# A change to a kernel

A Trainium2 kernel in Tile. Each change is traced through the code before it is run; then its result is given, and at the end why.

## The inputs

From the reference program:

~~~python
D_MODEL = 1024
BATCH = 1
SEQ = 128
DEPTH = 1
DEC_BATCH = 1
DEC_SEQ = 2048
PAST_LEN = 128
GRID_W = 64
W_BR = 512
N_BRANCH = 3
H_A = 4
DK = 128
DV = 128
CONV_K = 3
DELTA_CHUNK = 64
G_B = 4
CH_B = W_BR // G_B
CHUNK_B = 128
G_C = 4
CH_C = W_BR // G_C
N_IN = 3 * W_BR + 4 * H_A + 6 * W_BR + N_BRANCH * D_MODEL
EPS = 1e-6
kernel_name = 'hybrid_delta_sgu_fourier_flow_step'
_drawn_inputs = setup_inputs
def setup_inputs(seed: int = 0) -> dict:
    key = jax.random.key(seed)
    ks = jax.random.split(key, 24)
    nrm = lambda k, s: jax.random.normal(k, s, jnp.float32)
    dt = jnp.exp(jax.random.uniform(ks[8], (DEPTH, 2, H_A), jnp.float32) * (np.log(0.1) - np.log(0.001)) + np.log(0.001))
    return {
        'x_prompt': nrm(ks[0], (BATCH, SEQ, D_MODEL)),
        'x_sample': nrm(ks[1], (DEC_BATCH, DEC_SEQ, D_MODEL)),
        'state_delta': 0.5 * nrm(ks[2], (DEC_BATCH, DEPTH, 2, H_A, DK, DV)),
        'c': nrm(ks[3], (DEC_BATCH, D_MODEL)),
        'c_ctx': nrm(ks[4], (D_MODEL,)),
        'ln_g': 1.0 + 0.05 * nrm(ks[5], (DEPTH, D_MODEL)),
        'w_ada': 0.5 * D_MODEL ** -0.5 * nrm(ks[6], (DEPTH, D_MODEL, 3 * D_MODEL)),
        'b_ada': 0.02 * nrm(ks[7], (DEPTH, 3 * D_MODEL)),
        'w_in': D_MODEL ** -0.5 * nrm(ks[9], (DEPTH, D_MODEL, N_IN)),
        'conv_w': CONV_K ** -0.5 * nrm(ks[10], (DEPTH, CONV_K, 3 * W_BR)),
        'a_log': jnp.log(jax.random.uniform(ks[11], (DEPTH, 2, H_A), jnp.float32, 1.0, 16.0)),
        'dt_bias': dt + jnp.log(-jnp.expm1(-dt)),
        'o_norm_g': 1.0 + 0.05 * nrm(ks[12], (DEPTH, DV)),
        'sgu_norm_g': 1.0 + 0.05 * nrm(ks[13], (DEPTH, W_BR)),
        'w_spatial': CHUNK_B ** -0.5 * nrm(ks[14], (DEPTH, G_B, CHUNK_B, CHUNK_B)),
        'b_spatial': 1.0 + 0.02 * nrm(ks[15], (DEPTH, G_B, CHUNK_B)),
        'w_branch': W_BR ** -0.5 * nrm(ks[16], (DEPTH, N_BRANCH, W_BR, D_MODEL)),
        'w_out': D_MODEL ** -0.5 * nrm(ks[17], (DEPTH, D_MODEL, D_MODEL)),
        'final_g': 1.0 + 0.05 * nrm(ks[18], (D_MODEL,)),
    }
def setup_inputs(seed=0):
    import zlib
    import numpy as np
    out = dict(_drawn_inputs(seed))
    spreads = {}
    factors = {'state_delta': 4.312, 'o_norm_g': 8.0, 'sgu_norm_g': 8.0, 'b_spatial': 8.0}
    for name, (base, spread) in spreads.items():
        noise = np.random.default_rng([zlib.crc32(name.encode()), seed]).standard_normal(out[name].shape)
        drawn = base * np.exp(spread * noise) if base else spread * noise
        out[name] = __import__('jax').numpy.asarray(drawn.astype(out[name].dtype))
    for name, factor in factors.items():
        out[name] = (out[name] * factor).astype(out[name].dtype)
    return out
~~~

## The kernel

This version passes the check below. Parts that the changes do not touch are left out, as marked.

~~~python
import math
from contextlib import ExitStack
import numpy as np
import concourse.bass as bass
import concourse.tile as tile
from concourse import mybir
from concourse._compat import with_exitstack
F32 = mybir.dt.float32
F16 = mybir.dt.float16
I32 = mybir.dt.int32
BF16 = mybir.dt.bfloat16
AF = mybir.ActivationFunctionType
ALU = mybir.AluOpType
PSUM = bass.MemoryType.PSUM
DRAM = bass.MemoryType.DRAM
AX = mybir.AxisListType
P = 128
D = 1024
KT = 8
NS = 2048
NP = 128
NTOK = NS + NP
NCH = NTOK // P
H = 4
WB = 512
EPS = 1e-6
C_QKV, C_BD, C_ZA, C_U, C_V, C_ZB, C_XC, C_ZC, C_G = 0, 1536, 1552, 2064, 2576, 3088, 3600, 4112, 4624
QUOTA = 2.0
FS = 4096.0
TBS = [(0, 512), (512, 512), (1024, 512), (1536, 512), (2048, 128)]
_CONSTS = [
    ("ident", P), ("ones", P), ("tri_f", P), ("tri_b", P), ("neg_f", P), ("neg_b", P),
    ("m1f", 2), ("m1b", 2), ("m2f", 1), ("m2b", 1), ("bm", 4),
    ("dft2", P), ("dftcs", 2 * P), ("dftms", P),
    ("rc", P), ("rms", P), ("rmc", P), ("rxa", P), ("rxb", P),
]
_COFF = {}
_n = 0
for _name, _w in _CONSTS:
    _COFF[_name] = (_n, _n + _w)
    _n += _w
_CW = _n
_CF = _COFF["dft2"][0]
def _const_array():
# ... lines 45 to 63 left out
    f = np.zeros((64, 64))
    for n_, (kind, k) in enumerate(planes):
        ang = 2 * np.pi * (c * k % 64) / 64
        f[:, n_] = (np.cos(ang) if kind == "c" else np.sin(ang)) / 8.0
    d2 = np.zeros((P, 64, 2))
    for r in range(2):
# ... lines 70 to 78 left out
    def bd(ms):
        m = np.zeros((P, P))
        for n_, x in enumerate(ms):
            m[n_ * 32:(n_ + 1) * 32, n_ * 32:(n_ + 1) * 32] = x
        return m
    out["rc"] = bd([C32] * 4)
    out["rms"] = bd([-S32] * 4)
    out["rmc"] = bd([-C32] * 4)
    out["rxa"] = bd([C32, -S32, -S32, -S32])
    out["rxb"] = bd([-S32, -C32, -C32, -C32])
    return np.ascontiguousarray(np.concatenate([out[n_] for n_, _ in _CONSTS], 1).astype(np.float32))
class _W:
    pass
@with_exitstack
def hybrid_flow_kernel(ctx: ExitStack, tc: tile.TileContext, x_prompt, x_sample, state_delta, c, c_ctx, ln_g, w_ada,
# ... lines 94 to 96 left out
    V, A, G, PE, SY = nc.vector, nc.scalar, nc.gpsimd, nc.tensor, nc.sync
    uid = [0]
    def nm(s):
        uid[0] += 1
        return f"{s}_{uid[0]}"
    def pool(stack, name, bufs, **kw):
        return stack.enter_context(tc.tile_pool(name=name, bufs=bufs, **kw))
    def sb(pl, shape, tag, dt=F32, bufs=None):
        kw = {} if bufs is None else {"bufs": bufs}
        return pl.tile(list(shape), dt, tag=tag, name=nm(tag), **kw)
    cp = pool(ctx, "cp", 1)
    xnp = pool(ctx, "xnp", 1)
    wp = pool(ctx, "wp", 2)
    drp = pool(ctx, "drp", 1, space=DRAM)
    ps_mm = pool(ctx, "ps_mm", 3, space=PSUM)
    ps_d = pool(ctx, "ps_d", 3, space=PSUM)
    ps_x = pool(ctx, "ps_x", 2, space=PSUM)
    ep = pool(ctx, "ep", 2)
    def bank(pl, shape, tag="b"):
        return pl.tile(list(shape), F32, tag=tag, name=nm(tag))
    def dram(name, shape, dt=F32):
        return drp.tile(list(shape), dt, tag=name, name=name)
    cst = sb(cp, [P, _CF], "cst")
    SY.dma_start(cst, consts[:, 0:_CF])
    K = {n_: cst[:, a:b] for n_, (a, b) in _COFF.items() if b <= _CF}
# ... lines 122 to 126 left out
    def mm(out, l, r, start=True, stop=True):
        PE.matmul(out, l, r, start=start, stop=stop)
    def rsqrt(out, ss, mul, w):
        G.tensor_scalar(out, ss, mul, EPS, ALU.mult, ALU.add)
        G.tensor_tensor(out, out, mhalf.to_broadcast([P, w]), ALU.pow)
    def scales(ss, pl, tag):
        ps = bank(ps_x, [P, 1])
        sb16 = sb(pl, [P, 1], tag + "b", BF16)
        V.tensor_copy(sb16, ss)
        mm(ps, ones16, sb16)
        t = sb(pl, [P, 4], tag)
        V.tensor_copy(t[:, 0:1], ps)
        h = t[:, 3:4].bitcast(I32)
        V.tensor_scalar(h, t[:, 0:1].bitcast(I32), 24, None, ALU.logical_shift_right)
        V.tensor_scalar(t[:, 1:2].bitcast(I32), h, -8388608.0, 204.0 * 8388608, ALU.mult, ALU.add)
        V.tensor_scalar(t[:, 2:3].bitcast(I32), h, 8388608.0, 50.0 * 8388608, ALU.mult, ALU.add)
        return t[:, 1:2], t[:, 2:3]
    def load_w(src, nkt, cols=P, hi=None, lo=None, tag="w", bufs=5):
        w = _W()
        st = sb(wp, [P, nkt, cols], "wst", bufs=2)
        SY.dma_start(st, src.rearrange("(k p) c -> p k c", p=P))
        w.hi = sb(wp, [P, nkt, cols], tag + "hi", F16, bufs=bufs) if hi is None else hi
        w.lo = sb(wp, [P, nkt, cols], tag + "lo", F16, bufs=bufs) if lo is None else lo
        ss = sb(wp, [P, 1], "wss", bufs=4)
        A.activation(w.lo, st, AF.Square, accum_out=ss)
        s, inv = scales(ss, wp, "wsc")
        A.activation(w.hi, st, AF.Copy, scale=s)
        V.scalar_tensor_tensor(w.lo, st, s, w.hi, ALU.mult, ALU.subtract)
        w.inv = sb(wp, [P, 1], "winv", bufs=10)
        V.tensor_mul(w.inv, inv, isx)
        return w
    xh = sb(xnp, [P, KT, NTOK], "xh", F16)
    xl = sb(xnp, [P, KT, NTOK], "xl", F16)
    def gemm_T(ps, w, c0, rh, rl, nkt=KT, start=True, stop=True):
        for k in range(nkt):
            mm(ps, w.hi[:, k, c0:c0 + P], rh[:, k, :], start and k == 0, False)
            mm(ps, w.hi[:, k, c0:c0 + P], rl[:, k, :], False, False)
            mm(ps, w.lo[:, k, c0:c0 + P], rh[:, k, :], False, stop and k == nkt - 1)
    def gemm_N(ps, lh, ll, w, c0, n, nkt=KT):
        for k in range(nkt):
            mm(ps, lh[:, k, :], w.hi[:, k, c0:c0 + n], k == 0, False)
            mm(ps, lh[:, k, :], w.lo[:, k, c0:c0 + n], False, False)
            mm(ps, ll[:, k, :], w.hi[:, k, c0:c0 + n], False, k == nkt - 1)
    w_in_, w_ada_, b_ada_ = w_in[0], w_ada[0], b_ada[0]
    xs_, xp_ = x_sample[0], x_prompt[0]
    def xrows(t0, n):
        return xs_[t0:t0 + n, :] if t0 < NS else xp_[t0 - NS:t0 - NS + n, :]
    wlist = []
# ... lines 175 to 178 left out
        for db in range(KT):
# ... lines 180 to 182 left out
    def fetch(upto):
        while len(wdone) < min(upto, len(wlist)):
            src, nkt, tag, bufs = wlist[len(wdone)]
            wdone.append(load_w(src, nkt, tag=tag, bufs=bufs))
    def getw(n=1, ahead=0):
        i = wnext[0]
        wnext[0] += n
        fetch(i + n + ahead)
        r = wdone[i:i + n]
        return r[0] if n == 1 else r
    def ahead(n):
        fetch(wnext[0] + n)
    class Pace:
        def __init__(self):
            self.gen, self.acc, self.quota = None, 0.0, 1.0
        def start(self, gen, quota):
            self.gen, self.acc, self.quota = gen, 0.0, quota
        def tick(self, us):
            self.acc += us
            while self.gen is not None and self.acc >= self.quota:
                self.acc -= self.quota
                if next(self.gen, 0) == 0:
                    self.gen = None
        def drain(self):
            while self.gen is not None:
                if next(self.gen, 0) == 0:
                    self.gen = None
    pace = Pace()
    NPRM = 65
# ... lines 212 to 235 left out
        st = sb(p0p, [P, KT, 256], "ast", bufs=3)
        SY.dma_start(st, w_ada_[:, blk * 256:(blk + 1) * 256].rearrange("(k p) c -> p k c", p=P))
        ps = bank(ps_d, [2, 256])
# ... lines 239 to 252 left out
    V.tensor_add(bss[:, 2:3], bss[:, 0:1], bss[:, 1:2])
    sx, isx = scales(bss[:, 2:3], cp, "xsc")
    V.tensor_scalar(ms, ms, sx, None, ALU.mult)
    V.tensor_scalar(sh, sh, sx, None, ALU.mult)
    szD = dram("sz", [H, P, NTOK])
    zaw = getw(4)
    for t0, tn in TBS:
        g = 0 if t0 < NS else 1
        nt = tn // P
        xt = sb(p0p, [P, nt, D], "xt")
        SY.dma_start(xt, xrows(t0, tn).rearrange("(j p) d -> p j d", p=P))
        jk = sb(p0p, [P, D], "jk", F16, bufs=1)
        xss = sb(p0p, [P, nt], "xss")
        for j in range(nt):
            A.activation(jk, xt[:, j, :], AF.Square, accum_out=xss[:, j:j + 1])
        rs = sb(p0p, [P, nt], "rs")
        rsqrt(rs, xss, 1.0 / D, nt)
        for j in range(nt):
            V.tensor_scalar(xt[:, j, :], xt[:, j, :], rs[:, j:j + 1], None, ALU.mult)
        for k in range(KT):
# ... lines 273 to 276 left out
            V.tensor_scalar(t, ps, ms[:, k, g:g + 1], sh[:, k, g:g + 1], ALU.mult, ALU.add)
            A.copy(xh[:, k, t0:t0 + tn], t)
            G.tensor_tensor(xl[:, k, t0:t0 + tn], t, xh[:, k, t0:t0 + tn], ALU.subtract)
        for g in range(4):
            ps = bank(ps_mm, [P, tn])
            gemm_T(ps, zaw[g], 0, xh[:, :, t0:t0 + tn], xl[:, :, t0:t0 + tn])
            sg = sb(ep, [P, tn], "sg", bufs=4)
            A.activation(sg, ps, AF.Sigmoid, scale=zaw[g].inv)
            V.scalar_tensor_tensor(sg, ps, zaw[g].inv, sg, ALU.mult, ALU.mult)
            SY.dma_start(szD[g, :, t0:t0 + tn], sg)
    p0.close()
    ahead(2)
    LP = NTOK + 4
    dps = ExitStack()
    dp = pool(dps, "dp", 1, side="right")
    dsh = [P, 2, NCH, H]
    beta, eg, egl, ed, neg = [sb(dp, dsh, n_) for n_ in ("beta", "eg", "egl", "ed", "neg")]
    decD = [dram(f"dec{t}", [P, 2, WB]) for t in range(NCH)]
    qkvD = dram("qkv", [12, P, LP - 2])
    dl = ExitStack()
    dq = pool(dl, "dqa", 1, side="right")
    a1 = ExitStack()
    a1p = pool(a1, "a1p", 2)
    def decays():
        bdw = load_w(w_in_[:, C_BD:C_BD + 16], KT, 16)
# ... lines 302 to 305 left out
        for d in range(2):
            A.activation(beta[:, d], pbv[:, 0, d], AF.Sigmoid, scale=bdw.inv)
        yield 1
        NH = 2 * NCH * H
        dec = sb(a1p, [P, 2, NCH, H], "dec", bufs=1)
        for d in range(2):
            V.tensor_scalar(dec[:, d], pbv[:, 1, d], bdw.inv, None, ALU.mult)
        dtb = sb(a1p, [P, 2, H], "dtb", bufs=1)
        al = sb(a1p, [P, 2, H], "al", bufs=1)
        SY.dma_start(dtb, dt_bias.rearrange("o d h -> o (d h)").to_broadcast([P, 8]).rearrange("p (d h) -> p d h", d=2))
        SY.dma_start(al, a_log.rearrange("o d h -> o (d h)").to_broadcast([P, 8]).rearrange("p (d h) -> p d h", d=2))
        A.activation(al, al, AF.Exp)
        for d in range(2):
            V.tensor_tensor(dec[:, d], dec[:, d], dtb[:, d, :].rearrange("p (o h) -> p o h", o=1).to_broadcast([P, NCH, H]), ALU.add)
        flat = lambda t: t.rearrange("p d c h -> p (d c h)")
        e0 = sb(a1p, [P, NH], "e0", bufs=1)
        V.scalar_tensor_tensor(e0, flat(dec), -1.0, flat(dec), ALU.mult, ALU.max)
        A.activation(e0, e0, AF.Exp, scale=-1.0)
        e1 = sb(a1p, [P, NH], "e1", bufs=1)
        V.tensor_scalar(e1, e0, 1.0, None, ALU.add)
# ... lines 326 to 336 left out
        for d in range(2):
            V.scalar_tensor_tensor(gg[:, d], e2.rearrange("p (d c h) -> p d c h", d=2, h=H)[:, d], -1.0,
                                   al[:, d, :].rearrange("p (o h) -> p o h", o=1).to_broadcast([P, NCH, H]), ALU.mult, ALU.mult)
        pg = bank(ps_d, [P, 2, NH])
        HN = NH // 2
# ... lines 342 to 347 left out
        A.activation(flat(egl), pg[:, 1, :], AF.Exp)
        V.tensor_tensor(flat(ed), pg[:, 1, :], flat(gam), ALU.subtract)
        A.activation(flat(ed), flat(ed), AF.Exp)
        V.tensor_scalar(flat(neg), flat(eg), -1.0, None, ALU.mult)
# ... lines 352 to 355 left out
            PE.transpose(pt, flat(gam)[:, d * HN:(d + 1) * HN], ident)
            gr = sb(a1p, [HN, P], "gr", bufs=1)
            V.tensor_copy(gr, pt)
            SY.dma_start(gamR[d], gr)
        for t in range(NCH):
            row = sb(dq, [P, 2, H, P], "dc")
            for d in range(2):
                SY.dma_start(row[:, d], gamR[d, t * H:(t + 1) * H, :].rearrange("h (o i) -> o h i", o=1).to_broadcast([P, H, P]))
            for d in range(2):
                for h in range(H):
                    V.scalar_tensor_tensor(row[:, d, h, :], row[:, d, h, :], gam[:, d, t, h:h + 1], K["neg_f" if d == 0 else "neg_b"], ALU.subtract, ALU.min)
            yield 1
            A.activation(row, row, AF.Exp)
            SY.dma_start(decD[t], row.rearrange("p d h i -> p d (h i)"))
            yield 1
    pace.start(decays(), 5.0)
    for ct in range(12):
        w = getw(1, 2)
        for half in range(1):
            raw = sb(a1p, [P, LP], "raw")
            G.memset(raw[:, 0:1], 0.0)
            G.memset(raw[:, NS + 1:NS + 3], 0.0)
            G.memset(raw[:, LP - 1:LP], 0.0)
            for t0, tn in TBS:
                ps = bank(ps_mm, [P, tn])
                gemm_T(ps, w, 0, xh[:, :, t0:t0 + tn], xl[:, :, t0:t0 + tn])
                o = t0 + 1 if t0 < NS else t0 + 3
                A.activation(raw[:, o:o + tn], ps, AF.Copy, scale=w.inv)
                pace.tick(tn / 100)
            y = sb(a1p, [P, LP - 2], "cy")
            V.tensor_scalar(y, raw[:, 0:LP - 2], convw(0, ct), None, ALU.mult)
            V.scalar_tensor_tensor(y, raw[:, 1:LP - 1], convw(1, ct), y, ALU.mult, ALU.add)
            V.scalar_tensor_tensor(y, raw[:, 2:LP], convw(2, ct), y, ALU.mult, ALU.add)
            A.activation(raw[:, 1:LP - 1], y, AF.Sigmoid)
            G.tensor_tensor(y, y, raw[:, 1:LP - 1], ALU.mult)
            SY.dma_start(qkvD[ct], y)
    pace.drain()
    a1.close()
    qkT = [dram(f"qkT{t}", [P, 2, WB]) for t in range(NCH)]
    kvD = [dram(f"kv{t}", [P, 2, WB]) for t in range(NCH)]
    nD = [[dram(f"n{d}_{t}", [P, 2, WB], F16) for t in range(NCH)] for d in range(2)]
    qkD = [[dram(f"qk{d}_{t}", [P, WB]) for t in range(NCH)] for d in range(2)]
    ofD = [dram(f"of{t}", [P, WB]) for t in range(NCH)]
    obD = [dram(f"br{n}", [4, P, NTOK]) for n in range(3)]
    oss = [sb(cp, [P, 20], f"oss{n}") for n in range(3)]
    GROUPS = [list(range(0, 4)), list(range(4, 8)), list(range(8, 12)), list(range(12, 16)), [16]]
    ndD = [dram(f"nd{g}", [2, P, len(ts), H, 32]) for g, ts in enumerate(GROUPS)]
    eD = [dram(f"ei{g}", [2, P, len(ts), H, P], F16) for g, ts in enumerate(GROUPS)]
    e32D = [dram(f"es{g}", [2, P, len(ts), H, 32]) for g, ts in enumerate(GROUPS)]
    hs = lambda h: slice(h * P, (h + 1) * P)
    def chunk_off(t):
        return t * P if t < 16 else NS + 2
    def bc(col, n):
        return col.rearrange("p (h o) -> p h o", o=1).to_broadcast([P, H, n])
    def h3(ap):
        return ap.rearrange("p (h x) -> p h x", h=H)
    def prep(g, ci, t):
        tok = sb(dq, [P, 2, WB], "tok")
        qn = sb(dq, [P, WB], "qn")
        ss = sb(dq, [P, 2, H], "ss2", bufs=2)
        for part in range(3):
            ps = bank(ps_d, [P, WB])
# ... lines 418 to 424 left out
            sq = sb(dq, [P, WB], "sq")
            A.activation(sq, ps, AF.Square)
            V.tensor_reduce(ss[:, part, :], h3(sq), AX.X, ALU.add)
            G.tensor_scalar(ss[:, part, :], ss[:, part, :], EPS, None, ALU.add)
            G.tensor_tensor(ss[:, part, :], ss[:, part, :], mhalf.to_broadcast([P, H]), ALU.pow)
            if part == 0:
                G.tensor_scalar(ss[:, 0, :], ss[:, 0, :], P ** -0.5, None, ALU.mult)
            V.tensor_tensor(h3(qn if part == 0 else tok[:, 0, :]), h3(ps), bc(ss[:, part, :], P), ALU.mult)
            yield 1
        SY.dma_start(kvD[t], tok)
        T = sb(dq, [P, 2, WB], "T")
        for part in range(2):
            ps = bank(ps_d, [P, WB])
            for h in range(H):
                PE.transpose(ps[:, hs(h)], (qn if part == 0 else tok[:, 0, :])[:, hs(h)], ident)
            A.copy(T[:, part, :], ps)
        SY.dma_start(qkT[t], T)
# ... lines 442 to 444 left out
        ps = bank(ps_d, [P, WB])
# ... lines 446 to 448 left out
        for d in range(2):
# ... lines 450 to 452 left out
            for B in range(4):
                G.tensor_copy(nd[32 * B:32 * B + 32, d], h3(n_)[32 * B:32 * B + 32, :, 32 * B:32 * B + 32])
            n16 = sb(dq, [P, 2, WB], "n16", F16, bufs=2)
            A.activation(n16[:, 0, :], n_, AF.Copy, scale=FS)
            V.scalar_tensor_tensor(n16[:, 1, :], n_, FS, n16[:, 0, :], ALU.mult, ALU.subtract)
            SY.dma_start(nD[d][t], n16)
            yield 1
        SY.dma_start(ndD[g][:, :, ci].rearrange("d p h i -> p d h i"), nd)
        ps = bank(ps_d, [P, WB])
# ... lines 462 to 468 left out
    def base_inverse(g):
        nt = len(GROUPS[g])
        nb = 4 * nt
        X = sb(dq, [P, 2048], "XB")[:, 0:1024]
        E = sb(dq, [P, 1024], "E")
        tmp = sb(dq, [P, 1024], "Et")
        if nt < 4:
            V.memset(X, 0.0)
            V.memset(tmp, 0.0)
        b3 = lambda t_: t_.rearrange("p (j i) -> p j i", j=32)
        blk = lambda t_, d, B: b3(t_[d * 64 + B * 16:d * 64 + B * 16 + nb, :])
        for d in range(2):
            for B in range(4):
                SY.dma_start(blk(X if d == 0 else tmp, d, B), ndD[g][d, 32 * B:32 * B + 32].rearrange("j t h i -> (t h) j i"))
        V.tensor_copy(b3(X[64:P, :]), tmp[64:P, :].rearrange("p (i j) -> p j i", j=32))
        G.memset(E, 0.0)
        G.memset(E[:, 0:1024:33], 1.0)
        X3, E3 = b3(X), b3(E)
        for k in range(31, 0, -1):
            n_ = 32 - k
            t3 = tmp[:, 0:k * n_].rearrange("p (j i) -> p j i", j=k)
            V.tensor_tensor(t3, X3[:, 0:k, k:k + 1].to_broadcast([P, k, n_]), E3[:, k:k + 1, k:32].to_broadcast([P, k, n_]), ALU.mult)
            V.tensor_tensor(E3[:, 0:k, k:32], E3[:, 0:k, k:32], t3, ALU.subtract)
            if k % 2 == 0:
                yield 1
        V.tensor_copy(b3(tmp), E.rearrange("p (i j) -> p j i", j=32))
        yield 1
        e16 = sb(dq, [P, 32, 2, 2, 32], "XB", F16)
        for w_, src in enumerate((E, tmp)):
            A.activation(e16[:, :, w_, 0, :], b3(src), AF.Copy, scale=FS)
            V.scalar_tensor_tensor(e16[:, :, w_, 1, :], b3(src), FS, e16[:, :, w_, 0, :], ALU.mult, ALU.subtract)
        yield 1
        for d in range(2):
# ... lines 502 to 507 left out
    def level(d, t):
# ... lines 509 to 516 left out
        R = sb(dq, [P, WB], "R", bufs=2)
# ... lines 518 to 526 left out
        def mm3(out, l, r):
            mm(out, l[0], r[0], True, False)
            mm(out, l[0], r[1], False, False)
            mm(out, l[1], r[0], False, True)
        nl = lambda h: (n_[:, 0, hs(h)], n_[:, 1, hs(h)])
        sub = lambda t_, h, b: (t_[:, 0, h, :, b, :], t_[:, 1, h, :, b, :])
        ps = bank(ps_d, [P, H, 64])
        for h in range(H):
            mm3(ps[:, h].rearrange("p (a c) -> p a c", a=2), nl(h), sub(T16, h, b0))
        Q = sb(dq, [P, 2, H, 64], "Q", F16)
# ... lines 537 to 567 left out
        ps = bank(ps_d, [P, H, 64])
        for h in range(H):
            mm3(ps[:, h], nl(h), half(T16, h, a0))
        Q = sb(dq, [P, 2, H, 64], "Q", F16)
# ... lines 572 to 576 left out
        ps = bank(ps_d, [64, H, 64])
# ... lines 578 to 581 left out
    def scan_dir(d):
        order = [16] + (list(range(16)) if d == 0 else list(range(15, -1, -1)))
        lev = level(d, order[0])
        for R in lev:
            yield 1
        S = None
        for s_, t in enumerate(order):
            nlev = level(d, order[s_ + 1]) if s_ < 16 else iter(())
            R2 = next(nlev, None)
            kT_ = sb(dq, [P, WB], "sk", bufs=2)
            kn_ = sb(dq, [P, WB], "skn")
            v_ = sb(dq, [P, WB], "sv", bufs=2)
            qk_ = sb(dq, [P, WB], "sqk")
            if S is not None:
                qT_ = sb(dq, [P, WB], "sq_")
                SY.dma_start(kT_, qkT[t][:, 1, :])
            SY.dma_start(v_, kvD[t][:, 1, :])
            SY.dma_start(kn_, kvD[t][:, 0, :])
            if S is not None:
                SY.dma_start(qT_, qkT[t][:, 0, :])
            SY.dma_start(qk_, qkD[d][t])
            for h in range(H):
                G.tensor_scalar(kn_[:, hs(h)], kn_[:, hs(h)], ed[:, d, t, h:h + 1], None, ALU.mult)
            if S is not None:
                ps = bank(ps_d, [P, WB])
                for h in range(H):
# ... lines 608 to 619 left out
            S2 = None
            if not last:
                ps = bank(ps_d, [P, WB])
                for h in range(H):
                    mm(ps[:, hs(h)], kn_[:, hs(h)], u[:, hs(h)])
                S2 = sb(dq, [P, WB], "S", bufs=2)
                if S is not None:
                    for h in range(H):
                        V.scalar_tensor_tensor(S2[:, hs(h)], S[:, hs(h)], egl[:, d, t, h:h + 1], ps[:, hs(h)], ALU.mult, ALU.add)
                else:
                    A.copy(S2, ps)
                    SY.dma_start(new_state[0, 0, d].rearrange("h k v -> k h v"), h3(S2))
                next(nlev, None)
                yield 1
            o = sb(dq, [P, WB], "o")
            if S is not None:
                ps = bank(ps_d, [P, WB])
                for h in range(H):
                    mm(ps[:, hs(h)], qT_[:, hs(h)], S[:, hs(h)])
                for h in range(H):
                    A.activation(o[:, hs(h)], ps[:, hs(h)], AF.Copy, scale=eg[:, d, t, h:h + 1])
            ps = bank(ps_d, [P, WB])
            for h in range(H):
                mm(ps[:, hs(h)], qk_[:, hs(h)], u[:, hs(h)])
            if S is not None:
                V.tensor_tensor(o, o, ps, ALU.add)
            else:
                A.copy(o, ps)
            if s_ == 0:
# ... lines 649 to 653 left out
            if d == 0:
                SY.dma_start(ofD[t], o)
            else:
                finish(t, o)
                yield 1
            S, R = S2, R2
    def finish(t, o):
        of = sb(dq, [P, WB], "of")
        SY.dma_start(of, ofD[t])
        G.tensor_tensor(o, o, of, ALU.add)
        A.activation(of, o, AF.Square)
        ss = sb(dq, [P, H], "oss")
        V.tensor_reduce(ss, h3(of), AX.X, ALU.add)
        rsqrt(ss, ss, 1.0 / P, H)
        V.tensor_tensor(h3(o), h3(o), bc(ss, P), ALU.mult)
        ps = bank(ps_d, [P, WB])
        for h in range(H):
            PE.transpose(ps[:, hs(h)], o[:, hs(h)], ident)
        SY.dma_start(h3(of), szD[:, :, t * P:(t + 1) * P].rearrange("h p t -> p h t"))
        V.scalar_tensor_tensor(o, ps, ong, of, ALU.mult, ALU.mult)
        A.activation(of, o, AF.Square, accum_out=oss[0][:, t:t + 1])
        SY.dma_start(obD[0][:, :, t * P:(t + 1) * P].rearrange("h p t -> p h t"), h3(o))
    def delta():
        nonlocal dq
        for g, ts in enumerate(GROUPS):
            for ci, t in enumerate(ts):
                yield from prep(g, ci, t)
            yield from base_inverse(g)
        dl.close()
        dq = pool(dl, "dqb", 1, side="right")
        for d in range(2):
            yield from scan_dir(d)
        dl.close()
        dps.close()
    pace.start(delta(), QUOTA)
    def gate_unit(n, g, ti, w, src):
        t0, tn = TBS[ti]
        ps = bank(ps_mm, [P, tn])
        gemm_T(ps, w, 0, xh[:, :, t0:t0 + tn], xl[:, :, t0:t0 + tn])
        sg = sb(ep, [P, tn], "sg", bufs=4)
        A.activation(sg, ps, AF.Sigmoid, scale=w.inv)
        V.scalar_tensor_tensor(sg, ps, w.inv, sg, ALU.mult, ALU.mult)
        o = sb(ep, [P, tn], "st", bufs=3)
        G.tensor_tensor(o, sg, src, ALU.mult)
        A.activation(sg, o, AF.Square, accum_out=oss[n][:, g * 5 + ti:g * 5 + ti + 1])
        SY.dma_start(obD[n][g, :, t0:t0 + tn], o)
        pace.tick(tn / 100)
    vsD = dram("vs", [4, P, NTOK])
    bs = ExitStack()
    bp = pool(bs, "bp", 2)
    bsp = sb(bp, [P, 4, P], "bsp", bufs=1)
    SY.dma_start(bsp, b_spatial[0].rearrange("g (o p) -> o g p", o=1).to_broadcast([P, 4, P]))
    vw = getw(4, 1)
    wsT = sb(bp, [P, 4, P], "wsT", bufs=1)
    wsn = sb(bp, [P, 4, P], "vn")
    SY.dma_start(wsn, w_spatial[0].rearrange("g p q -> p g q"))
    ps = bank(ps_x, [P, 4, P])
    for g in range(4):
        PE.transpose(ps[:, g, :], wsn[:, g, :], ident)
    V.tensor_copy(wsT, ps)
    vinv = sb(bp, [P, 4], "vinv", bufs=1)
    for i in range(4):
        V.tensor_copy(vinv[:, i:i + 1], vw[i].inv)
    for t in range(NCH):
        ps = bank(ps_mm, [P, 4, P])
        for i in range(4):
            gemm_N(ps[:, i, :], xh[:, :, t * P:(t + 1) * P], xl[:, :, t * P:(t + 1) * P], vw[i], 0, P)
        vn = sb(bp, [P, 4, P], "vn")
        V.tensor_tensor(vn, ps, vinv.rearrange("p (i o) -> p i o", o=1).to_broadcast([P, 4, P]), ALU.mult)
        vs = sb(bp, [P, 4, P], "vs")
        ss = sb(bp, [P, 1], "vss")
        A.activation(vs, vn, AF.Square, accum_out=ss)
        rsqrt(ss, ss, 1.0 / WB, 1)
        V.tensor_scalar(vn, vn, ss, None, ALU.mult)
        ps = bank(ps_x, [P, 4, P])
        for g in range(4):
            mm(ps[:, g, :], vn[:, g, :], wsT[:, g, :])
        for g in range(4):
            V.scalar_tensor_tensor(vs[:, g, :], ps[:, g, :], sgug(g), bsp[:, g, :], ALU.mult, ALU.add)
        SY.dma_start(vsD[:, :, t * P:(t + 1) * P].rearrange("g p t -> p g t"), vs)
        pace.tick(5.2)
    bs.close()
    for g in range(4):
        uw, zw = getw(2, 2)
        for ti, (t0, tn) in enumerate(TBS):
            st = sb(ep, [P, tn], "st", bufs=3)
            SY.dma_start(st, vsD[g][:, t0:t0 + tn])
            ps = bank(ps_mm, [P, tn])
            gemm_T(ps, uw, 0, xh[:, :, t0:t0 + tn], xl[:, :, t0:t0 + tn])
            V.scalar_tensor_tensor(st, ps, uw.inv, st, ALU.mult, ALU.mult)
            pace.tick(tn / 100)
            gate_unit(1, g, ti, zw, st)
    fs = ExitStack()
    fp = pool(fs, "fp", 1)
    cf = sb(fp, [P, _CW - _CF], "cf")
    SY.dma_start(cf, consts[:, _CF:_CW])
    for n_, (a, b) in _COFF.items():
        if a >= _CF:
            K[n_] = cf[:, a - _CF:b - _CF]
    for g in range(4):
        xw, zw = getw(2, 2)
        for gh in range(1):
            yT = sb(fp, [P, NTOK], "yT", bufs=1)
            Y1 = sb(fp, [P, 64, 32], "Y1")
            for t in range(NCH):
                ps = bank(ps_mm, [P, P])
                gemm_N(ps, xh[:, :, t * P:(t + 1) * P], xl[:, :, t * P:(t + 1) * P], xw, 0, P)
                xc = sb(fp, [P, P], "xc", bufs=3)
                A.activation(xc, ps, AF.Copy, scale=xw.inv)
                if t < 16:
                    ps = bank(ps_x, [P, 64, 2])
                    mm(ps.rearrange("p a b -> p (a b)"), xc, K["dft2"])
                    V.tensor_copy(Y1[:, :, 2 * t:2 * t + 2], ps)
                else:
                    ps = bank(ps_x, [P, 2 * P])
                    mm(ps, xc, K["dftcs"])
                    yp = sb(fp, [P, 2 * P], "yp")
                    V.tensor_copy(yp, ps)
                    ps = bank(ps_x, [P, P])
                    mm(ps, K["dftcs"][:, 0:P], yp[:, 0:P], True, False)
                    mm(ps, K["dftms"], yp[:, P:2 * P], False, True)
                    A.copy(yT[:, NS:NTOK], ps)
                pace.tick(1.5)
            U = sb(fp, [P, 64, 32], "U")
            for q4 in range(4):
                pu = bank(ps_mm, [P, 4, P])
                for qq in range(4):
                    pl = q4 * 4 + qq
                    ps = bank(ps_x, [P, 2 * P])
                    mm(ps, Y1[:, pl * 4:pl * 4 + 4, :].rearrange("p a r -> p (a r)"), K["dftcs"])
                    X2 = sb(fp, [P, 2 * P], "X2", bufs=3)
                    (A.copy if qq % 2 else V.tensor_copy)(X2, ps)
                    ca, cb = ("rc", "rms") if pl < 8 else (("rxa", "rxb") if pl == 8 else ("rms", "rmc"))
                    mm(pu[:, qq, :], X2[:, 0:P], K[ca], True, False)
                    mm(pu[:, qq, :], X2[:, P:2 * P], K[cb], False, True)
                pace.tick(3.5)
                A.copy(U[:, q4 * 16:(q4 + 1) * 16, :].rearrange("p a r -> p (a r)"), pu.rearrange("p a r -> p (a r)"))
            yv = yT[:, 0:NS].rearrange("p (r k) -> p k r", k=64)
            V.tensor_tensor(yv[:, 1:32, :], U[:, 1:32, :], U[:, 33:64, :], ALU.add)
            G.tensor_tensor(yv[:, 63:32:-1, :], U[:, 1:32, :], U[:, 33:64, :], ALU.subtract)
            V.tensor_copy(yv[:, 0:1, :], U[:, 0:1, :])
            V.tensor_copy(yv[:, 32:33, :], U[:, 32:33, :])
            for ti, (t0, tn) in enumerate(TBS):
                gate_unit(2, g, ti, zw, yT[:, t0:t0 + tn])
    fs.close()
    mD = dram("mrg", [KT, P, NTOK])
    HALVES = [(0, 1024, TBS[0:2]), (1024, 1152, TBS[2:])]
    def branch_pair(n, big, cols):
        ss = sb(ep, [P, 1], "bss2")
        V.tensor_reduce(ss, oss[n][:, 0:cols], AX.X, ALU.add)
        s, inv = scales(ss, ep, "bsc")
        o16 = sb(big, [P, 2, 4, NTOK], "big", F16)
        for t0, tn in TBS:
            for g in range(0, 4, 2):
                st = sb(big, [P, 2, tn], "mrow", bufs=2)
                SY.dma_start(st, obD[n][g:g + 2, :, t0:t0 + tn].rearrange("g p t -> p g t"))
                A.activation(o16[:, 0, g:g + 2, t0:t0 + tn], st, AF.Copy, scale=s)
                V.scalar_tensor_tensor(o16[:, 1, g:g + 2, t0:t0 + tn], st, s, o16[:, 0, g:g + 2, t0:t0 + tn], ALU.mult, ALU.subtract)
        return o16, inv
    def merge(n, first, cols, each=None, halves=HALVES):
        ms_ = ExitStack()
        big = pool(ms_, "big", 1)
        o16, inv = branch_pair(n, big, cols)
        for db in range(KT):
            gw, bw = getw(2, 2)
            binv = sb(ep, [P, 2], "binv")
            V.tensor_mul(binv[:, 0:1], inv, bw.inv)
            V.tensor_mul(binv[:, 1:2], binv[:, 0:1], sx)
            for h0, hn, tbs in halves:
                mrow = sb(big, [P, hn], "mrow", bufs=2)
                if not first:
                    SY.dma_start(mrow, mD[db][:, h0:h0 + hn])
                for t0, tn in tbs:
                    ps = bank(ps_mm, [P, tn])
                    gemm_T(ps, gw, 0, xh[:, :, t0:t0 + tn], xl[:, :, t0:t0 + tn])
                    sg = sb(ep, [P, tn], "sg", bufs=4)
                    A.activation(sg, ps, AF.Sigmoid, scale=gw.inv)
                    ps = bank(ps_mm, [P, tn])
                    gemm_T(ps, bw, 0, o16[:, 0, :, t0:t0 + tn], o16[:, 1, :, t0:t0 + tn], nkt=4)
                    mr = mrow[:, t0 - h0:t0 - h0 + tn]
                    if first:
                        V.scalar_tensor_tensor(mr, ps, binv[:, 1:2], sg, ALU.mult, ALU.mult)
                    else:
                        V.scalar_tensor_tensor(sg, ps, binv[:, 1:2], sg, ALU.mult, ALU.mult)
                        G.tensor_tensor(mr, mr, sg, ALU.add)
                    pace.tick(tn * 0.015)
                SY.dma_start(mD[db][:, h0:h0 + hn], mrow)
            if each is not None:
                each(db)
        ms_.close()
    gateD = dram("gate", [2, D])
    def gate_row(blk):
        st = sb(wp, [P, KT, P], "wst", bufs=2)
        SY.dma_start(st, w_ada_[:, 2 * D + blk * P:2 * D + (blk + 1) * P].rearrange("(k p) c -> p k c", p=P))
        ps = bank(ps_x, [2, P])
        for k in range(KT):
            mm(ps, scT[:, k, :], st[:, k, :], k == 0, k == KT - 1)
        gr = sb(ep, [2, P], "gr")
        br2 = sb(ep, [2, P], "br2")
        SY.dma_start(br2, b_ada_[None, 2 * D + blk * P:2 * D + (blk + 1) * P].to_broadcast([2, P]))
        V.tensor_add(gr, ps, br2)
        SY.dma_start(gateD[:, blk * P:(blk + 1) * P], gr)
    merge(1, True, 20, gate_row)
    merge(2, False, 20)
    pace.drain()
    orp = pool(ctx, "orp", 1, side="right")
    whi = sb(orp, [P, KT, D], "wohi", F16)
    wlo = sb(orp, [P, KT, D], "wolo", F16)
    winv = sb(orp, [P, KT], "winv8")
    def out_w(i):
        w = load_w(w_out[0][:, i * P:(i + 1) * P], KT, hi=whi[:, :, i * P:(i + 1) * P], lo=wlo[:, :, i * P:(i + 1) * P])
        V.tensor_mul(winv[:, i:i + 1], w.inv, sx)
    merge(0, False, 17, out_w, HALVES[::-1])
    wo = _W()
    wo.hi, wo.lo = whi, wlo
    op = pool(ctx, "op", 2)
    gb = sb(op, [P, 2, D], "gb", bufs=1)
    SY.dma_start(gb, gateD.rearrange("(o g) d -> o g d", o=1).to_broadcast([P, 2, D]))
    fg = sb(op, [P, D], "fg", bufs=1)
    SY.dma_start(fg, final_g[None, :].to_broadcast([P, D]))
    def out_prep(t):
        mt = sb(op, [P, KT, P], "mt", bufs=3)
        SY.dma_start(mt, mD[:, :, t * P:(t + 1) * P].rearrange("k p t -> p k t"))
        mh = sb(op, [P, KT, P], "mh", F16)
        ml = sb(op, [P, KT, P], "ml", F16)
        ss = sb(op, [P, 1], "mss")
        A.activation(ml, mt, AF.Square, accum_out=ss)
        s, inv = scales(ss, op, "msc")
        A.activation(mh, mt, AF.Copy, scale=s)
        V.scalar_tensor_tensor(ml, mt, s, mh, ALU.mult, ALU.subtract)
        inv8 = sb(op, [P, KT], "inv8")
        V.tensor_scalar(inv8, winv, inv, None, ALU.mult)
        xr = sb(op, [P, D], "xr")
        SY.dma_start(xr, xrows(t * P, P))
        return mt, mh, ml, inv8, xr
    order = [16] + list(range(8, 16)) + list(range(8))
    nxt = out_prep(order[0])
    for i_, t in enumerate(order):
        g = 0 if t < 16 else 1
        mt, mh, ml, inv8, xr = nxt
        if i_ < 16:
            nxt = out_prep(order[i_ + 1])
        hh = sb(op, [P, D], "hh")
        G.tensor_tensor(mt, gb[:, g, :].rearrange("p (k x) -> p k x", k=KT), inv8.rearrange("p (k o) -> p k o", o=1).to_broadcast([P, KT, P]), ALU.mult)
        gt = mt.rearrange("p k x -> p (k x)")
        for i in range(2):
            cs = slice(i * 512, (i + 1) * 512)
            ps = bank(ps_mm, [P, 512])
            gemm_N(ps, mh, ml, wo, i * 512, 512)
            V.tensor_tensor(hh[:, cs], ps, gt[:, cs], ALU.mult)
            G.tensor_tensor(hh[:, cs], hh[:, cs], xr[:, cs], ALU.add)
        ss2 = sb(op, [P, 1], "hss")
        A.activation(xr, hh, AF.Square, accum_out=ss2)
        rsqrt(ss2, ss2, 1.0 / D, 1)
        V.scalar_tensor_tensor(hh, hh, ss2, fg, ALU.mult, ALU.mult)
        SY.dma_start(y_sample[0, t * P:(t + 1) * P, :] if t < 16 else y_prompt[0], hh)
_INS = ['x_prompt', 'x_sample', 'state_delta', 'c', 'c_ctx', 'ln_g', 'w_ada', 'b_ada', 'w_in', 'conv_w', 'a_log',
        'dt_bias', 'o_norm_g', 'sgu_norm_g', 'w_spatial', 'b_spatial', 'w_branch', 'w_out', 'final_g']
_OUTS = [((1, NP, D), 'float32'), ((1, NS, D), 'float32'), ((1, 1, 2, H, P, P), 'float32')]
def kernel(**inputs):
    import numpy as _np
    import concourse.bacc as _bacc
    import concourse.tile as _tile
    from concourse import mybir as _mybir
    from concourse.bass_utils import run_bass_kernel_spmd as _run
    nc = _bacc.Bacc("TRN2", target_bir_lowering=False, num_devices=1)
    arrays, args = {}, []
    for name in _INS + ["consts"]:
        a = _const_array() if name == "consts" else _np.ascontiguousarray(inputs[name])
        arrays[f"in_{name}_dram"] = a
        args.append(nc.dram_tensor(f"in_{name}_dram", a.shape, _mybir.dt.from_np(a.dtype), kind="ExternalInput").ap())
    for i, (shape, dtype) in enumerate(_OUTS):
        dt = _mybir.dt.from_np(_np.dtype(dtype))
        args.append(nc.dram_tensor(f"out_{i}_dram", shape, dt, kind="ExternalOutput").ap())
    with _tile.TileContext(nc, schedule_with_timeline_sim=True) as tc:
        hybrid_flow_kernel(tc, *args)
    r = _run(nc, [arrays], core_ids=[0])
    return tuple(r.results[0][f"out_{i}_dram"] for i in range(len(_OUTS)))
~~~

## The check

Each version is built for the chip and then run in the instruction-level simulator with its race detector on. The run must end, and the outputs must be finite and agree with the reference within bounds. A version can fail by a data race, a semaphore race, a deadlock, NaN or inf, wrong values, a read of memory that it has not written, or a refusal by the build. The simulator fills memory that was never written with NaN and refuses most reads of bytes that still belong to an earlier tile. Tile gives a tile its slot at its first write; tiles of one tag take their slots in the order in which the code first writes them, while other ready work may be reordered; a deadlock over slots is found when the kernel is built.

## Change 1, to the kernel above

~~~diff
--- before.py
+++ after.py
@@ -25,7 +25,7 @@
 WB = 512
 EPS = 1e-6
 C_QKV, C_BD, C_ZA, C_U, C_V, C_ZB, C_XC, C_ZC, C_G = 0, 1536, 1552, 2064, 2576, 3088, 3600, 4112, 4624
-QUOTA = 2.0
+QUOTA = 1.7
 FS = 4096.0
 TBS = [(0, 512), (512, 512), (1024, 512), (1536, 512), (2048, 128)]
 _CONSTS = [
@@ -368,7 +368,7 @@
             A.activation(row, row, AF.Exp)
             SY.dma_start(decD[t], row.rearrange("p d h i -> p d (h i)"))
             yield 1
-    pace.start(decays(), 5.0)
+    pace.start(decays(), 1.2)
     for ct in range(12):
         w = getw(1, 2)
         for half in range(1):
@@ -380,7 +380,8 @@
                 ps = bank(ps_mm, [P, tn])
                 gemm_T(ps, w, 0, xh[:, :, t0:t0 + tn], xl[:, :, t0:t0 + tn])
                 o = t0 + 1 if t0 < NS else t0 + 3
-                A.activation(raw[:, o:o + tn], ps, AF.Copy, scale=w.inv)
+                with tc.high_priority():
+                    A.activation(raw[:, o:o + tn], ps, AF.Copy, scale=w.inv)
                 pace.tick(tn / 100)
             y = sb(a1p, [P, LP - 2], "cy")
             V.tensor_scalar(y, raw[:, 0:LP - 2], convw(0, ct), None, ALU.mult)
@@ -691,8 +692,10 @@
         ps = bank(ps_mm, [P, tn])
         gemm_T(ps, w, 0, xh[:, :, t0:t0 + tn], xl[:, :, t0:t0 + tn])
         sg = sb(ep, [P, tn], "sg", bufs=4)
-        A.activation(sg, ps, AF.Sigmoid, scale=w.inv)
-        V.scalar_tensor_tensor(sg, ps, w.inv, sg, ALU.mult, ALU.mult)
+        with tc.high_priority():
+            A.activation(sg, ps, AF.Sigmoid, scale=w.inv)
+        with tc.high_priority():
+            V.scalar_tensor_tensor(sg, ps, w.inv, sg, ALU.mult, ALU.mult)
         o = sb(ep, [P, tn], "st", bufs=3)
         G.tensor_tensor(o, sg, src, ALU.mult)
         A.activation(sg, o, AF.Square, accum_out=oss[n][:, g * 5 + ti:g * 5 + ti + 1])
@@ -719,7 +722,8 @@
         for i in range(4):
             gemm_N(ps[:, i, :], xh[:, :, t * P:(t + 1) * P], xl[:, :, t * P:(t + 1) * P], vw[i], 0, P)
         vn = sb(bp, [P, 4, P], "vn")
-        V.tensor_tensor(vn, ps, vinv.rearrange("p (i o) -> p i o", o=1).to_broadcast([P, 4, P]), ALU.mult)
+        with tc.high_priority():
+            V.tensor_tensor(vn, ps, vinv.rearrange("p (i o) -> p i o", o=1).to_broadcast([P, 4, P]), ALU.mult)
         vs = sb(bp, [P, 4, P], "vs")
         ss = sb(bp, [P, 1], "vss")
         A.activation(vs, vn, AF.Square, accum_out=ss)
@@ -740,7 +744,8 @@
             SY.dma_start(st, vsD[g][:, t0:t0 + tn])
             ps = bank(ps_mm, [P, tn])
             gemm_T(ps, uw, 0, xh[:, :, t0:t0 + tn], xl[:, :, t0:t0 + tn])
-            V.scalar_tensor_tensor(st, ps, uw.inv, st, ALU.mult, ALU.mult)
+            with tc.high_priority():
+                V.scalar_tensor_tensor(st, ps, uw.inv, st, ALU.mult, ALU.mult)
             pace.tick(tn / 100)
             gate_unit(1, g, ti, zw, st)
     fs = ExitStack()
@@ -759,7 +764,8 @@
                 ps = bank(ps_mm, [P, P])
                 gemm_N(ps, xh[:, :, t * P:(t + 1) * P], xl[:, :, t * P:(t + 1) * P], xw, 0, P)
                 xc = sb(fp, [P, P], "xc", bufs=3)
-                A.activation(xc, ps, AF.Copy, scale=xw.inv)
+                with tc.high_priority():
+                    A.activation(xc, ps, AF.Copy, scale=xw.inv)
                 if t < 16:
                     ps = bank(ps_x, [P, 64, 2])
                     mm(ps.rearrange("p a b -> p (a b)"), xc, K["dft2"])
@@ -798,27 +804,29 @@
     fs.close()
     mD = dram("mrg", [KT, P, NTOK])
     HALVES = [(0, 1024, TBS[0:2]), (1024, 1152, TBS[2:])]
-    def branch_pair(n, big, cols):
+    ms_ = ExitStack()
+    big = pool(ms_, "big", 1)
+    def branch_pair(n, cols, halves):
         ss = sb(ep, [P, 1], "bss2")
         V.tensor_reduce(ss, oss[n][:, 0:cols], AX.X, ALU.add)
         s, inv = scales(ss, ep, "bsc")
         o16 = sb(big, [P, 2, 4, NTOK], "big", F16)
-        for t0, tn in TBS:
+        for t0, tn in [tb for hv in halves for tb in hv[2]]:
             for g in range(0, 4, 2):
                 st = sb(big, [P, 2, tn], "mrow", bufs=2)
                 SY.dma_start(st, obD[n][g:g + 2, :, t0:t0 + tn].rearrange("g p t -> p g t"))
                 A.activation(o16[:, 0, g:g + 2, t0:t0 + tn], st, AF.Copy, scale=s)
                 V.scalar_tensor_tensor(o16[:, 1, g:g + 2, t0:t0 + tn], st, s, o16[:, 0, g:g + 2, t0:t0 + tn], ALU.mult, ALU.subtract)
         return o16, inv
-    def merge(n, first, cols, each=None, halves=HALVES):
-        ms_ = ExitStack()
-        big = pool(ms_, "big", 1)
-        o16, inv = branch_pair(n, big, cols)
+    def merge(n, first, cols, each=None, halves=HALVES, mid=None):
+        o16, inv = branch_pair(n, cols, halves)
         for db in range(KT):
             gw, bw = getw(2, 2)
             binv = sb(ep, [P, 2], "binv")
             V.tensor_mul(binv[:, 0:1], inv, bw.inv)
             V.tensor_mul(binv[:, 1:2], binv[:, 0:1], sx)
+            if each is not None:
+                each(db)
             for h0, hn, tbs in halves:
                 mrow = sb(big, [P, hn], "mrow", bufs=2)
                 if not first:
@@ -827,20 +835,22 @@
                     ps = bank(ps_mm, [P, tn])
                     gemm_T(ps, gw, 0, xh[:, :, t0:t0 + tn], xl[:, :, t0:t0 + tn])
                     sg = sb(ep, [P, tn], "sg", bufs=4)
-                    A.activation(sg, ps, AF.Sigmoid, scale=gw.inv)
+                    with tc.high_priority():
+                        A.activation(sg, ps, AF.Sigmoid, scale=gw.inv)
                     ps = bank(ps_mm, [P, tn])
                     gemm_T(ps, bw, 0, o16[:, 0, :, t0:t0 + tn], o16[:, 1, :, t0:t0 + tn], nkt=4)
                     mr = mrow[:, t0 - h0:t0 - h0 + tn]
                     if first:
-                        V.scalar_tensor_tensor(mr, ps, binv[:, 1:2], sg, ALU.mult, ALU.mult)
+                        with tc.high_priority():
+                            V.scalar_tensor_tensor(mr, ps, binv[:, 1:2], sg, ALU.mult, ALU.mult)
                     else:
-                        V.scalar_tensor_tensor(sg, ps, binv[:, 1:2], sg, ALU.mult, ALU.mult)
+                        with tc.high_priority():
+                            V.scalar_tensor_tensor(sg, ps, binv[:, 1:2], sg, ALU.mult, ALU.mult)
                         G.tensor_tensor(mr, mr, sg, ALU.add)
                     pace.tick(tn * 0.015)
                 SY.dma_start(mD[db][:, h0:h0 + hn], mrow)
-            if each is not None:
-                each(db)
-        ms_.close()
+                if mid is not None and db == KT - 1:
+                    mid(h0)
     gateD = dram("gate", [2, D])
     def gate_row(blk):
         st = sb(wp, [P, KT, P], "wst", bufs=2)
@@ -863,7 +873,22 @@
     def out_w(i):
         w = load_w(w_out[0][:, i * P:(i + 1) * P], KT, hi=whi[:, :, i * P:(i + 1) * P], lo=wlo[:, :, i * P:(i + 1) * P])
         V.tensor_mul(winv[:, i:i + 1], w.inv, sx)
-    merge(0, False, 17, out_w, HALVES[::-1])
+    def out_prep(t, pl, tag):
+        mt = sb(pl, [P, KT, P], tag, bufs=2)
+        SY.dma_start(mt, mD[:, :, t * P:(t + 1) * P].rearrange("k p t -> p k t"))
+        mh = sb(orp, [P, KT, P], "mh", F16, bufs=2)
+        ml = sb(orp, [P, KT, P], "ml", F16, bufs=2)
+        ss = sb(orp, [P, 1], "mss", bufs=2)
+        A.activation(ml, mt, AF.Square, accum_out=ss)
+        s, inv = scales(ss, orp, "msc")
+        A.activation(mh, mt, AF.Copy, scale=s)
+        V.scalar_tensor_tensor(ml, mt, s, mh, ALU.mult, ALU.subtract)
+        inv8 = sb(orp, [P, KT], "inv8", bufs=3)
+        V.tensor_scalar(inv8, winv, inv, None, ALU.mult)
+        return mh, ml, inv8
+    pre = []
+    merge(0, False, 17, out_w, HALVES[::-1], lambda h0: pre.append(out_prep(16, big, "mrow")) if h0 else None)
+    ms_.close()
     wo = _W()
     wo.hi, wo.lo = whi, wlo
     op = pool(ctx, "op", 2)
@@ -871,36 +896,25 @@
     SY.dma_start(gb, gateD.rearrange("(o g) d -> o g d", o=1).to_broadcast([P, 2, D]))
     fg = sb(op, [P, D], "fg", bufs=1)
     SY.dma_start(fg, final_g[None, :].to_broadcast([P, D]))
-    def out_prep(t):
-        mt = sb(op, [P, KT, P], "mt", bufs=3)
-        SY.dma_start(mt, mD[:, :, t * P:(t + 1) * P].rearrange("k p t -> p k t"))
-        mh = sb(op, [P, KT, P], "mh", F16)
-        ml = sb(op, [P, KT, P], "ml", F16)
-        ss = sb(op, [P, 1], "mss")
-        A.activation(ml, mt, AF.Square, accum_out=ss)
-        s, inv = scales(ss, op, "msc")
-        A.activation(mh, mt, AF.Copy, scale=s)
-        V.scalar_tensor_tensor(ml, mt, s, mh, ALU.mult, ALU.subtract)
-        inv8 = sb(op, [P, KT], "inv8")
-        V.tensor_scalar(inv8, winv, inv, None, ALU.mult)
+    order = [16] + list(range(8, 16)) + list(range(8))
+    nxt = pre[0]
+    for i_, t in enumerate(order):
+        g = 0 if t < 16 else 1
+        mh, ml, inv8 = nxt
         xr = sb(op, [P, D], "xr")
         SY.dma_start(xr, xrows(t * P, P))
-        return mt, mh, ml, inv8, xr
-    order = [16] + list(range(8, 16)) + list(range(8))
-    nxt = out_prep(order[0])
-    for i_, t in enumerate(order):
-        g = 0 if t < 16 else 1
-        mt, mh, ml, inv8, xr = nxt
         if i_ < 16:
-            nxt = out_prep(order[i_ + 1])
+            nxt = out_prep(order[i_ + 1], op, "mt")
         hh = sb(op, [P, D], "hh")
-        G.tensor_tensor(mt, gb[:, g, :].rearrange("p (k x) -> p k x", k=KT), inv8.rearrange("p (k o) -> p k o", o=1).to_broadcast([P, KT, P]), ALU.mult)
-        gt = mt.rearrange("p k x -> p (k x)")
+        gt = sb(op, [P, KT, P], "gt")
+        G.tensor_tensor(gt, gb[:, g, :].rearrange("p (k x) -> p k x", k=KT), inv8.rearrange("p (k o) -> p k o", o=1).to_broadcast([P, KT, P]), ALU.mult)
+        gt = gt.rearrange("p k x -> p (k x)")
         for i in range(2):
             cs = slice(i * 512, (i + 1) * 512)
             ps = bank(ps_mm, [P, 512])
             gemm_N(ps, mh, ml, wo, i * 512, 512)
-            V.tensor_tensor(hh[:, cs], ps, gt[:, cs], ALU.mult)
+            with tc.high_priority():
+                V.tensor_tensor(hh[:, cs], ps, gt[:, cs], ALU.mult)
             G.tensor_tensor(hh[:, cs], hh[:, cs], xr[:, cs], ALU.add)
         ss2 = sb(op, [P, 1], "hss")
         A.activation(xr, hh, AF.Square, accum_out=ss2)
~~~

### Trace

1. The diff in order.
 - `QUOTA` 2.0 to 1.7, and the `decays()` quota 5.0 to 1.2: where generator steps fall among the foreground code.
 - `tc.high_priority()` around ScalarE or VectorE instructions that read `ps_mm` banks into `raw`, `sg`, `vn`, `st`, `xc`, `mr` and `hh`.
 - `big` is opened once, outside `merge`; `branch_pair(n, cols, halves)` walks the blocks of `halves`.
 - `each(db)` moves ahead of the halves; `mid(h0)` is added at `db == KT - 1`; `ms_.close()` moves after `merge(0)`.
 - `out_prep(t, pl, tag)`: `mt` comes from `pl`; `mh`, `ml`, `mss`, `msc`, `inv8` come from `orp`. Chunk 16 is prepared inside merge 0 under tag `mrow`.
 - The final loop loads `xr` itself and has a new tile `gt`.

2. `decays` quota. The first tick adds 5.12. Before, one `next` ran; now four run (5.12, 3.92, 2.72, 1.52, leaving 0.32). Twelve column tiles give 12 × 21.76 = 261, room for 217 steps against 52. Is `bdw` held across too many `w` tiles? It is now read sooner in code order, so the hold shortens. When the generator ends, `self.gen = None` ends the while loop. `pace.drain()` still precedes `a1.close()`. Lines 302-305 are left out, but an earlier finish cannot add foreground tiles between the generator's own accesses.

3. `QUOTA`. Does the switch from `dqa` to `dqb` move under a larger left pool? Ticks: the V phase gives 17 × 5.2 = 88, the U phase 4 × 43.5 = 174 (262 so far), the Fourier phase 4 × (25.5 + 14 + 21.8) = 245 (507), merges 1 and 2 give 261 each. `prep` shows about six or seven yields a chunk, near 115; `base_inverse` shows 15 even `k` plus three, over five groups, near 90. The switch at roughly step 205 falls near 410 before and near 350 now, both inside the Fourier phase. The exact count has left-out lines, but the margin to 507 is large. `fp` is under 36 KiB and `big` is larger, so the later overlap of `dqb` with `big` is the one that existed before. The right stack still closes in `delta()`, and `pace.drain()` still precedes `orp`.

4. Priorities. Can an evacuation run before its matmuls? Priority orders only ready work, and the read of `ps` depends on `gemm_T` or `gemm_N`. Can it take a slot and block? `sg` has 4 slots and `ps_mm` 3; the boosted Sigmoid is the first write of `sg` and is ready only once its bank is full, and first writes of one tag keep code order. In a merge trip the Sigmoid releases the first bank, then the second product needs one bank, then the VectorE instruction frees it. No cycle forms. The evacuation and the following matmuls remain ordered through the tracked banks, so no bank conflict arises.

5. One `big` pool over three merges. Merge 2 asks for the `big` tag's only slot while merge 1's last `gemm_T(ps, bw, ...)` may run. The first write, `A.activation(o16[:, 0, ...])`, waits for the old tile's release, whose accessors all precede it in code. Staging `st` goes through `mrow` with two slots. Before that write the needed slots belong to `mrow` tiles of merge 1, released by their stores; those stores do not need the new `o16`. It closes.
 Scale tiles: `bsc` has 2 slots in `ep`. Merge 0's third tile reuses merge 1's, whose last `inv` read is long past.

6. Block order. `[tb for hv in halves for tb in hv[2]]` gives 0, 512, then 1024, 1536, 2048 for `HALVES`, and 1024, 1536, 2048, 0, 512 when reversed. All five blocks of `o16`, planes 0 and 1, groups 0-3, are written in both.

7. `each(db)` earlier. `gate_row(blk)` and `out_w(i)` take `wst` (2 slots), read at once. Is `gw.inv` lost? `winv` has 10 slots: between the fetch of pair `db` in trip `db-1` and its last read come its partner, `out_w(db-1)`, pair `db+1` and `out_w(db)`, five tiles at most. It closes. `out_w` writes slices of `whi` and `wlo`, not `w` slots; `wsc` is read within `load_w`.

8. `mid`. At `db == 7` the first half is `h0 = 1024`, so the lambda calls `out_prep(16, big, "mrow")`; at `h0 = 0` it does nothing and `pre` has one entry. It reads `mD[:, :, 2048:2176]` for all eight `k`. Rows 0-6 were stored in earlier trips; row 7's `SY.dma_start(mD[db][:, h0:h0 + hn], mrow)` is the line just above. The Trainium skill's page on DMA says that a shared queue does not order a dependent DMA and that the completion semaphore must be waited on; Tile tracks this DRAM read-after-write and emits that wait.
 `winv` is read whole: `out_w(7)` ran before the halves of trip 7, so columns 0-7 are written. With the old position of `each`, column 7 would have been missing.
 Slots: `mrow` for 1024, then `mt`, then `mrow` for 0. `mt` needs 4096 bytes in a slot of 1152 × 4 = 4608 bytes. The third tile waits for the first one's store, already issued. No cycle.

9. The results outlive `ms_.close()`: `mh`, `ml`, `inv8` are in `orp`, and `mt` is no longer returned. Before, `mt` was overwritten as `gt`; now `gt` is written whole by GpSimd from `gb` and `inv8`, all SBUF, [P, 8, 128] F32. This is legal, and its first read follows.

10. Rotation. Trip 0 uses `pre[0]` and writes chunk 8's tiles in slot 2. Trip 1 prepares chunk 9, whose `mh` waits for trip 0's `gemm_N`, earlier in code. The last trip, `i_ = 16`, prepares nothing. `inv8` has 3 slots. `msc` has one slot in `orp`: `s` and `inv` are read by `Copy`, `scalar_tensor_tensor` and `inv8` before the next call, so it serialises without a cycle. `xr` is loaded before its GpSimd read, and the Square overwrites it after both adds.

11. Stacks. `big` is on the left, opened after `fs.close()`; `orp` is on the right and stays open. `ms_.close()` removes the top left pool before `op` opens.

12. Space, printed parts in bytes. `cst` 778 × 4 = 3112; `xh`, `xl` 69632; `wst` 8192; `whi`/`wlo` at the printed default of 5 slots 20480; `sg` and `st` 14336; `orp` 32800 + 8192. That is 156744. Merge 0 adds `big` 34816 + 9216 = 44032, giving 200776. The tail adds `gb` 8192, `fg` 4096, and `mt`, `xr`, `hh`, `gt` at 8192 each, 45056, giving 201800. The limit is about 208 KiB. The old tail was 148552 + 49152 = 197704, so the tail grows by 4096. The left-out `wlist` slot counts, the branch weight tags and small tiles must fit in about 11 KB. The total cannot be formed exactly; branch weights at 2 KiB a slot for two slots would still fit.

13. Forecast: no ordering or value fault stands in the printed lines. The riskiest new access is the early read of `mD` and `winv` in `out_prep(16, ...)`, closed by the store above `mid(h0)` and by `each(db)` placed before the halves. The remaining doubt is a refusal for space in the tail through left-out slot counts. A pass is expected.

Verdict before the run: it passes the check (chance of passing: 82 in 100).

### Result

The version passed the check.

## Why change 1 passed

A near version read memory that it had not written, or went out of bounds:

~~~text
RuntimeError: Attempt to read data for sbuf tensor winv8_3267_22753 (id: 2109) accessed memory that's potentially conflicting with
  - o_2810_19441 (line 106, id: 1809)
~~~

From that version to this one:

~~~diff
--- before.py
+++ after.py
@@ -826,4 +826,6 @@
             V.tensor_mul(binv[:, 0:1], inv, bw.inv)
             V.tensor_mul(binv[:, 1:2], binv[:, 0:1], sx)
+            if each is not None:
+                each(db)
             for h0, hn, tbs in halves:
                 mrow = sb(big, [P, hn], "mrow", bufs=2)
@@ -850,6 +852,4 @@
                 if mid is not None and db == KT - 1:
                     mid(h0)
-            if each is not None:
-                each(db)
     gateD = dram("gate", [2, D])
     def gate_row(blk):
~~~

The version holds because `winv` is complete before its new early reader. `mid(h0)` runs in merge 0 at `db == KT - 1`, inside the halves loop. It calls `out_prep(16, big, "mrow")`, whose `V.tensor_scalar(inv8, winv, inv, None, ALU.mult)` reads all eight columns. Column 7 is written only by `out_w(7)`, and `each(db)` now stands before `for h0, hn, tbs in halves:`, so that write precedes the read in code and Tile orders the pair.

The near version differs only in that place: `each(db)` stood after the halves. At `mid(1024)` only columns 0 to 6 had been written. The message names `winv8` as read and a tile `o` as the conflicting owner. Likely column 7 still held the bytes of an earlier `o` tile, whose pool was closed before `orp` opened; the message does not print the column.

The rule comes from the check and the message: the simulator refuses most reads of bytes that still belong to an earlier tile, and this read of `winv` is one of them. Tile orders accesses as the code lists them and cannot supply a write listed later. The kernel before the change was safe because `out_prep` ran after the whole merge.

The other early read, `mD` row 7, is kept right by the store just above `mid(h0)`; no run of a version without that order is shown.

On a chip. No chip run of this version is shown, and a pass in the simulator leaves that open.

The trace in hindsight. The forecast was right. Step 8 decided it: it placed `out_w(7)` before the halves of trip 7 and said that with the old position column 7 would be missing, which fits the near version's message.

Step 3's count "15 even `k` plus three" rests partly on left-out lines. The printed `base_inverse` shows two yields after the loop, and the third lies in left-out lines. Its `prep` count also rested on left-out lines, so the switch point near step 205 is an estimate.

Step 12's sums recount correctly (156744, 200776, 201800, 197704). Its allowance for branch weights was a guess; the pass settles that the build finds room and no slot deadlock.

To carry over. When a consumer is moved into the last trip of a loop that also fills its operand slice by slice, check that the last slice is written above the new call, because a whole-tile read needs every column.
